# A change to a kernel

A Trainium2 kernel in raw Bass. Each change is traced through the code before it is run; then its result is given, and at the end why.

## The inputs

From the reference program:

~~~python
D_MODEL = 2048
BATCH = 1
SEQ = 256
DEPTH = 1
PLE_DIM = 256
ATTN_HEADS = 16
ATTN_KV_HEADS = 4
ATTN_HEAD_DIM = 64
ATTN_GROUP = ATTN_HEADS // ATTN_KV_HEADS
ATTN_Q_WIDTH = ATTN_HEADS * ATTN_HEAD_DIM
ATTN_KV_WIDTH = ATTN_KV_HEADS * ATTN_HEAD_DIM
WINDOW = 128
ATTN_BLOCK = 128
ROPE_THETA = 10000.0
HGRN_WIDTH = D_MODEL // 2
HGRN_EXPAND = 128
HGRN_HEADS = HGRN_WIDTH // HGRN_EXPAND
HGRN_DK = HGRN_EXPAND
HGRN_DV = HGRN_WIDTH // HGRN_HEADS
HGRN_CHUNK = 64
D_FF = ((8 * D_MODEL + 3 * 256 - 1) // (3 * 256)) * 256
RMS_EPS = 1e-6
IN_SIZES = (ATTN_Q_WIDTH, ATTN_KV_WIDTH, ATTN_KV_WIDTH,
            HGRN_HEADS * HGRN_DK, HGRN_HEADS * HGRN_DK, HGRN_HEADS * HGRN_DV, HGRN_HEADS * HGRN_DV,
            D_MODEL, D_MODEL)
IN_WIDTH = sum(IN_SIZES)
DEPTH_2 = 2
D_FOURIER = D_MODEL // 2
FOURIER_GROUPS = 8
FOURIER_GROUP_DIM = D_FOURIER // FOURIER_GROUPS
V_HEAD_DIM = 128
D_ATTN = D_MODEL // 2
N_HEADS = D_ATTN // V_HEAD_DIM
QK_NOPE_DIM = 128
def setup_inputs(seed=0):
    out = dict(first_inputs(seed))
    for name, value in second_inputs(seed + 1).items():
        if name != "x":
            out[name + "_2"] = value
    return out
def setup_inputs(seed=0):
    import zlib
    import numpy as np
    out = dict(_drawn_inputs(seed))
    spreads = {}
    factors = {'attn_sinks': 3.077,
     'hgrn_gnorm': 3.795,
     'g_mix_post': 3.887,
     'g_ffn_pre': 3.934,
     'g_ffn_post': 5.387,
     'g_ple_pre': 8.0,
     'g_ple_post': 5.672,
     'b_ada_2': 8.0,
     'q_norm_2': 8.0,
     'w_q_b_2': 4.884,
     'kv_norm_2': 8.0}
    for name, (base, spread) in spreads.items():
        noise = np.random.default_rng([zlib.crc32(name.encode()), seed]).standard_normal(out[name].shape)
        drawn = base * np.exp(spread * noise) if base else spread * noise
        out[name] = __import__('jax').numpy.asarray(drawn.astype(out[name].dtype))
    for name, factor in factors.items():
        out[name] = (out[name] * factor).astype(out[name].dtype)
    return out
~~~

## The kernel

This version passes the check below. Parts that the changes do not touch are left out, as marked.

~~~python
from contextlib import ExitStack
from collections import deque
import numpy as np
import concourse.bass as bass
from concourse import mybir
F32 = mybir.dt.float32
F32R = mybir.dt.float32r
I32 = mybir.dt.int32
ALU = mybir.AluOpType
ACTF = mybir.ActivationFunctionType
AX = mybir.AxisListType
P = 128
D = 2048
DFF = 5632
NRAW = 4
NSPL = 4
LEAD = 3
SLACK = 4.5
EPS = 1e-6
MAGIC = 12582912.0
ALPHA = 4.0 ** 0.25
# ... lines 22 to 28 left out
K_IF = K_HM + 64 * len(LEVELS)
K_MH = K_IF + 32
K_N = K_MH + 4
# ... lines 32 to 43 left out
    half = 32
# ... lines 45 to 49 left out
    cs = np.concatenate([np.cos(ang) * sc, np.sin(ang) * sc], axis=1).astype(np.float32)
    cs = np.ascontiguousarray(cs[:, [*range(129), *range(256, 385)]])
# ... lines 52 to 68 left out
    for p0, p1 in FPARTS:
# ... lines 70 to 98 left out
    first, last = spans[0], spans[-1]
    units = sum(blocks[n][3] // 2 for n in range(first, last + 1)) - 12
    done, seen = 0, 0
# ... lines 102 to 110 left out
def program(nc, A, out):
    es = ExitStack()
    with es:
# ... lines 114 to 117 left out
        CST = sb("cst", [P, K_N])
        COLS = sb("cols", [P, 80])
        BCOL = sb("bcol", [P, 96])
        MOD = sb("mod", [P, 96])
        ROPE = sb("rope", [P, 2, 2, 2, 32])
        ST = sb("st", [P, 256])
        RAW = sb("raw", [P, NRAW, 1024])
        WH = sb("wh", [P, NSPL, 1024], F32R)
        WL = sb("wl", [P, NSPL, 1024], F32R)
# ... lines 127 to 131 left out
        BANK = [es.enter_context(nc.psum_tensor(f"bank{i}", [P, 512], F32)) for i in range(8)]
# ... lines 133 to 151 left out
        def put(eng, f, waits, sig=True, cost=0.1):
            flat = flatten(waits)
            end = max([clock[eng]] + [at_[w] + 0.1 for w in flat if w in at_]) + cost
            clock[eng] = end
            tok = None
            if sig:
                count[eng] += 1
                tok = (esem[eng], count[eng])
                at_[tok] = end + 0.15
            queue[eng].append((f, flat, esem[eng] if sig else None, 1))
            return tok
        def dma(eng, dst, src, s, waits):
            flat = flatten(waits)
            if s not in dsem:
                dsem[s] = [sem(f"d_{s}"), 0]
            dsem[s][1] += 16
            queue[eng].append((lambda e: e.dma_start(dst, src), flat, dsem[s][0], 16))
            clock["dma"] = max([clock["dma"]] + [at_[w] for w in flat if w in at_]) + size(dst) * 4 * dst.shape[0] / 360e3
            tok = (dsem[s][0], dsem[s][1])
            at_[tok] = clock["dma"] + 2.0
            return tok
        def now():
            return [(esem[n], count[n]) for n in esem if count[n]]
        def vcost(eng, ap):
            return 0.1 + size(ap) * (0.0025 if eng == "pool" else 0.00105)
        def mm(o, l, r, start, stop_, *w, sig=False, skip=False):
            return put("pe", lambda e: e.matmul(o, l, r, start=start, stop=stop_, skip_group_check=skip), w, sig,
                       size(r) / 2400.0 * (4 if r.dtype == F32 else 1) + 0.003)
        IDN = CST[:, K_ID:K_ID + P]
        ONES = CST[:, K_ONE:K_ONE + P]
        def tr(o, i, *w, sig=False, idn=None):
            idn = IDN if idn is None else idn
            return put("pe", lambda e: e.transpose(o, i, idn), w, sig, 0.12)
        def act(o, i, f, *w, scale=1.0, bias=None, accum=None):
            def g(e):
                k = {}
                if bias is not None:
                    k["bias"] = bias
                if accum is not None:
                    k["accum_out"] = accum
                return e.activation(o, i, f, scale=scale, **k)
            return put("act", g, w, cost=0.2 + size(o) / 1250.0)
        def tt(o, a, b, op, *w, eng="dve"):
            return put(eng, lambda e: e.tensor_tensor(o, a, b, op), w, cost=vcost(eng, o))
        def ts(o, a, s1, s2, op0, op1, *w, eng="dve"):
            if op1 is None:
                return put(eng, lambda e: e.tensor_scalar(o, a, s1, None, op0), w, cost=vcost(eng, o))
            return put(eng, lambda e: e.tensor_scalar(o, a, s1, s2, op0, op1), w, cost=vcost(eng, o))
        def stt(o, a, s, b, op0, op1, *w):
            return put("dve", lambda e: e.scalar_tensor_tensor(out=o, in0=a, scalar=s, in1=b, op0=op0, op1=op1), w,
                       cost=vcost("dve", o))
        def cp(o, i, *w, eng="dve"):
            if eng == "act":
                return act(o, i, ACTF.Copy, *w)
            return put(eng, lambda e: e.tensor_copy(o, i), w, cost=vcost(eng, o))
        def red(o, i, op, *w, negate=False):
            return put("dve", lambda e: e.tensor_reduce(o, i, AX.X, op, negate=negate), w, cost=vcost("dve", i))
        def kb(off, size):
            return AR[:, off * 256:(off + size) * 256]
# ... lines 211 to 249 left out
        acc_free = [[], []]
        free = deque([4, 5, 6, 7])
        bank_rel = {n: [] for n in range(4, 8)}
        def give(n, tok):
            bank_rel[n] = [tok]
            free.append(n)
        chain = deque()
        sides = []
# ... lines 258 to 268 left out
        def banks(n, *toks):
            yield from ready(*toks)
            while len(free) < n:
                yield
            return [free.popleft() for _ in range(n)]
# ... lines 274 to 294 left out
        def until(cond):
            n = 0
            while not cond():
                force[0] = n > 0
                step_all(cond)
                n += 1
                assert n < 5000, "stuck"
            force[0] = False
        def idle():
            until(lambda: not chain and not sides)
        CS = kb(48, 4)[:, 0:2 * 258].rearrange("p (k n) -> p k n", k=2)
# ... lines 306 to 317 stand in the diff
                        (bk,) = yield from banks(1, t_c)
                        t = mm(BANK[bk][:, :], CC[:, s * P:(s + 1) * P], WF[:, g:g + 4, :].rearrange("p g n -> p (g n)"),
                               True, True, t_c, bank_rel[bk], sig=True)
                        yield
                        t = cp(AB[:, s, g:g + 4, :].rearrange("p g n -> p (g n)"), BANK[bk][:, :], t, rel, eng="act")
# ... lines 323 to 334 stand in the diff
        t_cst = dma("sp", CST[:, K_ID:K_ID + P], A["k_cst"][:, K_ID:K_ID + P], "cst", [])
        STG = kb(2, 1)[0:16, 0:128]
        t_stg = dma("sp", STG, A["g_mix_pre"].rearrange("a (r c) -> (a r) c", c=P), "stg", [])
        t_x = [dma("sp", X0[:, :, 0:512], xd[:, :, 0:512], "x0", [])]
        STK, STB = kb(0, 1)[:, 0:128], kb(0, 1)[:, 128:256]
        rows = [("g_mix_pre", 0, 16), ("g_ffn_pre", 0, 16), ("g_ple_pre", 0, 16), ("c_2", 0, 16),
                ("q_norm_2", 0, 4), ("q_norm_2", 1, 4), ("kv_norm_2", 0, 2), ("kv_norm_2", 1, 2)]
        col, at = {}, 0
# ... lines 343 to 347 left out
        NSTK = at
# ... lines 349 to 357 left out
        LBR = kb(32, 8).rearrange("p (a n) -> p a n", a=2)
# ... lines 359 to 368 left out
        for k in A:
            if k.startswith("w_") and k.endswith("_2") and k != "w_fmix_2":
                for l in range(2):
                    WORK[f"{k}@{l}"] = A[k][l]
            elif k.startswith("w_") and k != "w_fmix_2":
                WORK[k] = A[k][0]
        blocks = plan()
        stream = stream_of(blocks)
        where = [n for n, it in enumerate(stream) if it[0] == "g"]
# ... lines 378 to 384 stand in the diff
        ada_n = [0]
        mod_tok = {}
        t_ccol = [None]
        def ada_reduce(l, c, buf, tok):
            o = MOD[:, 48 * l + 8 * c:48 * l + 8 * c + 8]
            for h in range(2):
                (bk,) = yield from banks(1, tok)
                for j in range(4):
                    t = tr(BANK[bk][:, j * P:(j + 1) * P], ADA[buf][:, (4 * h + j) * P:(4 * h + j + 1) * P],
# ... lines 394 to 403 left out
        def take_item():
            i = ptr[0]
            ptr[0] += 1
            it = stream[i]
            slot = i % NRAW
            rel = raw_rel[i - NRAW] if i >= NRAW else None
            if it[0] == "g":
                _, bn, k = it
                _, wn, row0, nk, n0, nw = blocks[bn]
                kk = min(2, nk - k)
# ... lines 414 to 424 stand in the diff
                _, l, c, k = it
                src = WORK[f"w_ada_2@{l}"][k * P:(k + 1) * P, c * 1024:(c + 1) * 1024]
                raw = RAW[:, slot, :]
                t = dma("sp", raw, src, f"w{slot}", [rel])
                buf = (ada_n[0] // 16) % 2
                cc = CCOL[:, k:k + 1]
                if k == 0:
                    assert ada_n[0] < 32 or ada_rel[buf] is not None
                    tl = ts(ADA[buf], raw, cc, None, ALU.mult, None, t, t_ccol[0], ada_rel[buf])
                    ada_rel[buf] = None
                else:
                    tl = stt(ADA[buf], raw, cc, ADA[buf], ALU.mult, ALU.add, t, ada_prev[0])
                ada_prev[0] = tl
                raw_rel.append(tl)
                ada_n[0] += 1
                if k == 15:
                    sides.append(ada_reduce(l, c, buf, tl))
# ... lines 442 to 448 stand in the diff
            bi[0] += 1
# ... lines 450 to 488 stand in the diff
            parts = []
            for k0 in range(0, len(kts), 2):
                kk = kts[k0:k0 + 2]
                if not parts:
                    (bk,) = yield from banks(1, toks)
                elif free:
                    (bk,) = yield from banks(1)
                else:
                    for z in parts:
                        put_split(*z)
                    parts = []
                    (bk,) = yield from banks(1)
                b = BANK[bk]
                for q in range(len(kk)):
                    for m in range(2):
                        f = q == 0 and m == 0
                        t = tr(b[:, q * 256 + m * P:q * 256 + (m + 1) * P],
                               nat[:, m, (k0 + q) * P:(k0 + q + 1) * P],
                               toks if f else None, bank_rel[bk] if f else None,
                               sig=(q == len(kk) - 1 and m == 1))
                if res is not None:
                    res["pe"] = t
                parts.append((bk, t, dst, kk, k0, scale, bias, tmp, tmp_rel))
            yield
            for z in parts:
                put_split(*z)
            yield
        def put_split(bk, t, dst, kk, k0, scale, bias, tmp, tmp_rel):
# ... lines 517 to 520 left out
            ps = BANK[bk][:, 0:n * 256].rearrange("p (k t) -> p k t", k=n)
            if bias is not None:
                T = tmp[(k0 // 2) % 2]
# ... lines 524 to 531 left out
                T = T.rearrange("p (k t) -> p k t", k=2)[:, 0:n, :]
                th = act(hi, T, ACTF.Copy, t, wr)
                tl = tt(lo, T, hi.bitcast(F32), ALU.subtract, th, wr)
                tmp_rel[(k0 // 2) % 2] = tl
            elif scale is not None:
                for q in range(n):
                    th = act(hi[:, q, :], ps[:, q, :], ACTF.Copy, t, wr, scale=scale[k0 + q])
                for q in range(n):
                    tl = stt(lo[:, q, :], ps[:, q, :], scale[k0 + q], hi[:, q, :].bitcast(F32),
                             ALU.mult, ALU.subtract, th)
                give(bk, tl)
            else:
                th = act(hi, ps, ACTF.Copy, t, wr)
                tl = tt(lo, ps, hi.bitcast(F32), ALU.subtract, th)
# ... lines 546 to 551 stand in the diff
                       cost=0.6)
        def rstd_of(ss, n, *w):
            m = ss.shape[1]
            s, r = stat(m), stat(m)
            t = red(s, ss, ALU.add, *w)
            t = ts(s, s, 1.0 / n, EPS, ALU.mult, ALU.add, t)
            t = tt(r, s, CST[:, K_MH:K_MH + m], ALU.pow, t, eng="pool")
            return r, t
        JUNK = kb(58, 2)
        junk = {"a": None}
        def square_sum(src, accum, *w):
            n = src.shape[-1]
            o = JUNK[:, 0:n]
            junk["a"] = act(o, src, ACTF.Square, *w, junk["a"], accum=accum)
            return junk["a"]
        t_id = t_cst
        def cols_gen():
# ... lines 569 to 574 left out
            t1 = cp(COLS[:, 0:NSTK], BANK[bk][:, 0:NSTK], t)
# ... lines 576 to 580 left out
        def cols_of(name, l=0):
            o = col[name, l]
            return [COLS[:, o + i:o + i + 1] for i in range(min(16, NSTK - o))]
        GM = ST[:, 0:16]
        bk = free.popleft()
# ... lines 586 to 597 left out
        for _ in x_part(0, {}):
# ... lines 599 to 617 left out
        SS = ST[:, 224:232].rearrange("p (m c) -> p m c", m=2)
        R1 = COLS[:, 76:78]
        NR1 = COLS[:, 78:80]
        first = {}
# ... lines 622 to 689 left out
        TA = kb(40, 4).rearrange("p (m n) -> p m n", m=2)
# ... lines 691 to 756 left out
        def attention(half):
            S = kb(72 + 8 * half, 4).rearrange("p (h k) -> p h k", h=4)
# ... lines 759 to 864 left out
        def tpose(src, toks, dsts, rd, eng, scale=None, rel=None):
# ... lines 866 to 945 left out
        def hgrn(b):
            E = kb(64 + 4 * b, 4)
            S = kb(72 + 4 * b, 4).rearrange("p (h m t) -> p h m t", h=4, m=2)
# ... lines 949 to 1042 left out
            SQ = S.rearrange("p h m t -> p (h m t)")
# ... lines 1044 to 1074 left out
        XR = kb(64, 16).rearrange("p (m n) -> p m n", m=2)
        ph3 = now()
        t_x2 = [dma("pool", XR[:, m, :], xd[:, m, :], f"xr{m}", [ph3]) for m in range(2)]
# ... lines 1078 to 1102 left out
        YR = kb(16, 16).rearrange("p (m n) -> p m n", m=2)
        GR = kb(32, 8)
        row_rel = [ph3]
        y_tok = {}
        def ev_post(acc, tok, done, n, t_row):
            rel = now() if n == 0 else None
            for m in range(2):
                t1 = square_sum(acc[m][:, :], SS[:, m, n:n + 1], tok, rel)
                t = tt(YR[:, m, n * 512:(n + 1) * 512], acc[m][:, :], GR[:, n * 512:(n + 1) * 512], ALU.mult,
                       tok, t1, t_row, rel)
            done(t)
            y_tok[n] = [t, t1]
            yield
        def residual(dst, scale, x_tok, nxt):
            while len([k for k in y_tok if isinstance(k, int)]) < 4:
                yield
            tks = [t for n in range(4) for t in y_tok[n]]
# ... lines 1120 to 1137 stand in the diff
                nxt[n] = t
            add(0)
# ... lines 1140 to 1152 stand in the diff
            r2, t = rstd_of(SS, D, t)
            nxt["r"] = cp(R1, r2, t, nxt["y_rd"])
        def row_load(name, l, place, key, rel):
            return dma("pool", place, A[name][l:l + 1, :].partition_broadcast(P).rearrange("p a n -> p (a n)"),
                       key, [rel])
# ... lines 1158 to 1179 stand in the diff
            yield
        def ev_up(acc, tok, done, c, kt0):
            for m in range(2):
                t = stt(U_[c % 2][:, m, :], acc[m][:, :], R1[:, m:m + 1], G_[c % 2][:, m, :], ALU.mult,
                        ALU.mult, tok, gk[c], u_free[c % 2], frel)
            done(t)
            g_free[c % 2] = [t]
            yield
# ... lines 1188 to 1196 stand in the diff
                    t = cp(YR[:, m, cs], acc[m][:, :], tok, frel, eng="act")
            elif part == 1:
# ... lines 1199 to 1212 stand in the diff
            ya[n] = t
            done(t)
            yield
        for part, (p0, p1) in enumerate(FPARTS):
# ... lines 1217 to 1236 stand in the diff
                t = cp(E_[:, m, n * 512:(n + 1) * 512], acc[m][:, :], tok, eng="act")
            e_tok[n] = t
            done(t)
# ... lines 1240 to 1249 stand in the diff
            done(t)
            yield
            cs = slice(n * 512, (n + 1) * 512)
            for m in range(2):
                t1 = tt(YR[:, m, cs], G[:, m, :], E_[:, m, cs], ALU.mult, t, e_tok[n], prel)
            yield
            for m in range(2):
                t = square_sum(YR[:, m, cs], SS[:, m, n:n + 1], t1)
# ... lines 1258 to 1311 stand in the diff
                for m in range(2):
                    t = cp(FY[:, m, n * 512:(n + 1) * 512], acc[m][:, :], tok, x_tok, eng="act")
                tk["u", n] = t
                done(t)
                yield
            def fourier():
                cu_rel = [x_tok, x_tok]
                while ("u", 1) not in tk or "ab" not in tk:
                    yield
                for g2 in range(4):
                    for g in (2 * g2, 2 * g2 + 1):
# ... lines 1323 to 1329 stand in the diff
                        cp(cu[:, :, 0, :], ps[:, :, 0:P], t, cu_rel[g % 2], eng="act")
                        cp(cu[:, 0, 1, :], ps[:, 0, P:0:-1], t, cu_rel[g % 2], eng="act")
                        t = act(cu[:, 1, 1, :], ps[:, 1, P:0:-1], ACTF.Copy, t, cu_rel[g % 2], scale=-1.0)
                        give(bk, t)
                        tc = t
                        yield
                    (bk,) = yield from banks(1, tc)
                    for g in (2 * g2, 2 * g2 + 1):
                        for m in range(2):
                            o = BANK[bk][:, (m * 2 + g % 2) * P:(m * 2 + g % 2 + 1) * P]
                            for s in range(2):
                                t = mm(o, CU[g % 2][:, s * 256 + m * P:s * 256 + (m + 1) * P], AB[:, s, g, :],
                                       s == 0, s == 1, [tc, tk["ab"]], bank_rel[bk],
                                       sig=(g % 2 == 1 and m == 1 and s == 1))
# ... lines 1344 to 1351 left out
            KR = [kb(24, 1), kb(11, 1)]
# ... lines 1353 to 1476 left out
            def mla(half):
# ... lines 1478 to 1480 left out
                for j in range(4):
# ... lines 1482 to 1509 left out
                    rel = [tp]
# ... lines 1511 to 1515 left out
                    for i in range(2):
                        h = 2 * j + i
                        for k in range(2):
                            tp = mm(BANK[bk][:, i * P:(i + 1) * P], PT[:, (2 * i + k) * P:(2 * i + k + 1) * P],
                                    VN[:, k, h * P:(h + 1) * P], k == 0, k == 1, [t, tk["v", j]], bank_rel[bk],
                                    sig=(i == 1 and k == 1))
# ... lines 1522 to 1526 left out
                    give(bk, t)
                    tk["ya", n, j] = t
                    yield
            s2 = [0]
            def stat2(n):
# ... lines 1532 to 1539 stand in the diff
            def note():
                while "fy" not in tk:
                    yield
                tk["fy_now"] = now()
            sides.append(note())
            zrel = [None]
            def ev_zf(acc, tok, done, n):
                while "fy_now" not in tk:
# ... lines 1548 to 1600 left out
            late = {}
            y_tk = {}
            def ev_o(acc, tok, done, n):
# ... lines 1604 to 1606 left out
                for m in range(2):
                    t = tt(Z[:, m, cs], acc[m][:, :], GW[:, cs], ALU.mult, tok, tk["gw"], tk["za_done"])
                done(t)
                for m in range(2):
                    t = stt(Z[:, m, cs], XR[:, m, cs], ALPHA, Z[:, m, cs], ALU.mult, ALU.add, t)
                for m in range(2):
                    t = put("dve", lambda e, m=m, n=n, cs=cs: e.bn_stats(BNS[:, m, n, :], Z[:, m, cs]), [t])
                y_tk[n] = t
                yield
            def note2():
# ... lines 1617 to 1659 stand in the diff
        "g_ffn_post", "g_ple_pre", "w_ple_gate", "w_ple_proj", "g_ple_post", "c_2", "positions_2",
        "w_ada_2", "b_ada_2", "w_in_2", "q_norm_2", "w_q_b_2", "kv_norm_2", "w_kv_b_2", "w_fmix_2",
        "w_out_2", "ln_g_2", "ln_b_2"]
def kernel(**inputs):
    import concourse.bacc as bacc
# ... lines 1665 to 1677 left out
~~~

## The check

Each version is built for the chip and then run in the instruction-level simulator with its race detector on. The run must end, and the outputs must be finite and agree with the reference within bounds. A version can fail by a data race, a semaphore race, a deadlock, NaN or inf, wrong values, a read of memory that it has not written, or a refusal by the build. The simulator fills memory that was never written with NaN and refuses most reads of bytes that still belong to an earlier tile.

## Change 1, to the kernel above

~~~diff
--- before.py
+++ after.py
@@ -306,12 +306,12 @@
         CC = kb(52, 1)
         WF = kb(53, 4).rearrange("p (g n) -> p g n", g=8)
         AB = kb(80, 8).rearrange("p (s g n) -> p s g n", s=2, g=8)
-        def prefetch(l, rel):
+        def prefetch(l, rel, tk):
             q = "pool" if l else "act"
             dma(q, CS, A["k_cs"].rearrange("(k p) n -> p k n", p=P), f"fc{l}", [rel])
             dma(q, CC, A["k_cc"], f"fc{l}", [rel])
             t_c = dma(q, WF, A["w_fmix_2"][l].rearrange("g c d -> c g d"), f"fc{l}", [rel])
-            tk = {"c": t_c}
+            tk["c"] = t_c
             def mixes():
                 for s in range(2):
                     for g in (0, 4):
@@ -323,12 +323,22 @@
                         give(bk, t)
                 tk["ab"] = t
             sides.append(mixes())
-            return tk
         class Split:
             def __init__(self, hi, lo):
                 self.hi, self.lo = hi, lo
                 self.tok = [None] * 16
                 self.read = [None] * 16
+                self.half = [[None, None] for _ in range(16)]
+                self.lent = [False] * 4
+            def need(self, kt, ms):
+                if len(ms) == 1 and self.half[kt][ms[0]] is not None:
+                    return self.half[kt][ms[0]]
+                return self.tok[kt]
+            def put(self, kts, m, tok):
+                for k in kts:
+                    self.half[k][m] = tok
+                    if None not in self.half[k]:
+                        self.tok[k] = list(self.half[k])
         H, Y = Split(HH, HL), Split(AH, AL)
         X0 = kb(72, 16).rearrange("p (m n) -> p m n", m=2)
         xd = A["x"].rearrange("b (m p) d -> p (b m) d", p=P)
@@ -378,7 +388,23 @@
         ptr = [0]
         raw_rel = []
         split_tok = []
-        unit_tok = []
+        slots = deque((WH[:, i, :], WL[:, i, :], None, None) for i in range(NSPL))
+        unit_slot = []
+        def lend(op, end):
+            for i in range(4):
+                op.lent[i] = True
+                ks = slice(4 * i, 4 * i + 4)
+                slots.append((op.hi[:, ks, :].rearrange("p k t -> p (k t)"), op.lo[:, ks, :].rearrange("p k t -> p (k t)"),
+                              [op.read[k] for k in range(4 * i, 4 * i + 4)], (op, i, end)))
+        def release(g, t):
+            wh, wl, _, lent = unit_slot[g]
+            if lent is None or g < lent[2] - 4:
+                slots.append((wh, wl, [t], lent))
+            else:
+                op, i, _ = lent
+                op.lent[i] = False
+                for k in range(4 * i, 4 * i + 4):
+                    op.read[k] = t
         ADA = [kb(80, 4), kb(84, 4)]
         ada_rel = [None, None]
         ada_prev = [None]
@@ -414,11 +440,11 @@
                 src = WORK[wn][row0 + k * P:row0 + (k + kk) * P, n0:n0 + nw].rearrange("(c p) n -> p c n", p=P)
                 raw = RAW[:, slot, 0:kk * nw]
                 t = dma("sp", raw.rearrange("p (c n) -> p c n", c=kk), src, f"w{slot}", [rel])
-                g = len(split_tok)
-                s = g % NSPL
-                prev = unit_tok[g - NSPL] if g >= NSPL else None
-                th = act(WH[:, s, 0:kk * nw], raw, ACTF.Copy, t, prev)
-                tl = tt(WL[:, s, 0:kk * nw], raw, WH[:, s, 0:kk * nw].bitcast(F32), ALU.subtract, th)
+                sl = slots.popleft()
+                wh, wl = sl[0][:, 0:kk * nw], sl[1][:, 0:kk * nw]
+                th = act(wh, raw, ACTF.Copy, t, sl[2])
+                tl = tt(wl, raw, wh.bitcast(F32), ALU.subtract, th, sl[2])
+                unit_slot.append(sl)
                 raw_rel.append(tl)
                 split_tok.append(tl)
             else:
@@ -442,7 +468,7 @@
         gu = [0]
         bi = [0]
         CCOL = COLS[:, 48:64]
-        def block(name, operand, kts, evac, *args, early=None):
+        def block(name, operand, kts, evac, *args, early=None, split=None, borrow=None):
             nm, wn, row0, nk, n0, nw = blocks[bi[0]]
             assert nm == name and nk == len(kts), (nm, name, nk)
             a = bi[0] % 2
@@ -450,39 +476,55 @@
             until(lambda: acc_free[a] is not None)
             rel, acc_free[a] = acc_free[a], None
             acc = (BANK[2 * a], BANK[2 * a + 1])
-            until(lambda: operand.tok[kts[0]] is not None)
+            nu = (nk + 1) // 2
+            g0 = gu[0]
+            if borrow is not None:
+                lend(*borrow(g0))
+            if split is None:
+                order = [(u, (0, 1)) for u in range(nu)]
+            else:
+                order = [(u, (m,)) for m in range(2) for u in range(nu)]
+            part = []
+            def done(tok):
+                part.append(tok)
+                if len(part) == (2 if split == "last" else 1):
+                    acc_free[a] = list(part)
             t = None
-            for u in range(0, nk, 2):
-                kk = min(2, nk - u)
-                g = gu[0]
-                lim = where[min(g + LEAD, len(where) - 1)]
-                while ptr[0] <= lim:
+            for at, (u, ms) in enumerate(order):
+                g = g0 + u
+                kk = min(2, nk - 2 * u)
+                n = 0
+                while ptr[0] < len(stream) and slots and (n < 2 or len(unit_slot) <= g):
+                    n += stream[ptr[0]][0] == "g"
                     take_item()
                 for q in range(kk):
-                    kt = kts[u + q]
-                    until(lambda: operand.tok[kt] is not None)
-                    s = g % NSPL
-                    wh = WH[:, s, q * nw:(q + 1) * nw]
-                    wl = WL[:, s, q * nw:(q + 1) * nw]
-                    for m in range(2):
+                    kt = kts[2 * u + q]
+                    until(lambda: operand.need(kt, ms) is not None)
+                    wh = unit_slot[g][0][:, q * nw:(q + 1) * nw]
+                    wl = unit_slot[g][1][:, q * nw:(q + 1) * nw]
+                    for m in ms:
                         o = acc[m][:, 0:nw]
                         hi = operand.hi[:, kt, m * P:(m + 1) * P]
                         lo = operand.lo[:, kt, m * P:(m + 1) * P]
                         f = u + q == 0
-                        e = u + q == nk - 1
-                        mm(o, hi, wh, f, False, operand.tok[kt], split_tok[g], rel if f else None)
+                        e = 2 * u + q == nk - 1
+                        mm(o, hi, wh, f, False, operand.need(kt, ms), split_tok[g], rel if f else None)
                         mm(o, hi, wl, False, False)
-                        t = mm(o, lo, wh, False, e, sig=(q == kk - 1 and m == 1))
-                unit_tok.append(t)
-                for q in range(kk):
-                    operand.read[kts[u + q]] = t
-                gu[0] += 1
+                        t = mm(o, lo, wh, False, e, sig=(q == kk - 1 and m == ms[-1]))
+                if 1 in ms:
+                    release(g, t)
+                    for q in range(kk):
+                        operand.read[kts[2 * u + q]] = t
+                gu[0] = min(g0 + at + 1, g0 + nu)
+                if split == "last" and at == nu - 1:
+                    chain.append(evac(acc, t, done, 0, *args))
                 step_all()
-            def done(tok):
-                acc_free[a] = [tok]
             if early is not None:
                 quick.append(early(acc, t, done, *args))
-            (sides if name == "pproj" else chain).append(evac(acc, t, done, *args))
+            if split == "last":
+                chain.append(evac(acc, t, done, 1, *args))
+            elif evac is not None:
+                (sides if name == "pproj" else chain).append(evac(acc, t, done, *args))
         def tr_split(nat, toks, dst, kts, scale=None, bias=None, tmp=None, tmp_rel=None, res=None):
             if not isinstance(toks, list):
                 toks = [toks]
@@ -546,6 +588,39 @@
                 give(bk, tl)
             for k in kk:
                 dst.tok[k] = tl
+        def tr_half(nat, toks, dst, kts, m, scale, bias=None, tmp=None, tmp_rel=None, res=None):
+            n = len(kts)
+            (bk,) = yield from banks(1, toks)
+            for q in range(n):
+                t = tr(BANK[bk][:, q * P:(q + 1) * P], nat[:, q * P:(q + 1) * P], toks if q == 0 else None,
+                       bank_rel[bk] if q == 0 else None, sig=(q == n - 1))
+            if res is not None:
+                res["pe"] = t
+            yield
+            while any(dst.lent[k // 4] for k in kts):
+                yield
+            wr = [dst.read[k] for k in kts]
+            hi = dst.hi[:, kts[0]:kts[0] + n, m * P:(m + 1) * P]
+            lo = dst.lo[:, kts[0]:kts[0] + n, m * P:(m + 1) * P]
+            ps = BANK[bk][:, 0:n * P].rearrange("p (k t) -> p k t", k=n)
+            if bias is None:
+                for q in range(n):
+                    th = act(hi[:, q, :], ps[:, q, :], ACTF.Copy, t, wr, scale=scale[q])
+                for q in range(n):
+                    tl = stt(lo[:, q, :], ps[:, q, :], scale[q], hi[:, q, :].bitcast(F32), ALU.mult, ALU.subtract, th)
+                give(bk, tl)
+            else:
+                T = tmp.rearrange("p (k t) -> p k t", k=n)
+                tm = []
+                for q in range(n):
+                    tm.append(act(T[:, q, :], ps[:, q, :], ACTF.Identity, t, tmp_rel.get(id(tmp)), scale=scale[q],
+                                  bias=bias[q]))
+                give(bk, tm[-1])
+                th = act(hi, T, ACTF.Copy, tm, wr)
+                tl = tt(lo, T, hi.bitcast(F32), ALU.subtract, th, wr)
+                tmp_rel[id(tmp)] = tl
+            dst.put(kts, m, tl)
+            yield
         BNS = ST[:, 96:144].rearrange("p (m c s) -> p m c s", m=2, c=4)
         def bn_stats(m, c, src, *w):
             return put("dve", lambda e: e.bn_stats(BNS[:, m, c, :], src[:, m, c * 512:(c + 1) * 512]), w,
@@ -1120,18 +1195,6 @@
             r, t_r = rstd_of(SS, D, tks)
             def add(n):
                 cs = slice(n * 512, (n + 1) * 512)
-                if scale is None:
-                    t1 = act(YR[:, 1, cs], YR[:, 1, cs], ACTF.Copy, t_r, tks, scale=r[:, 1:2])
-                    t1 = tt(XR[:, 1, cs], YR[:, 1, cs], XR[:, 1, cs], ALU.add, t1, x_tok, eng="pool")
-                    t = stt(XR[:, 0, cs], YR[:, 0, cs], r[:, 0:1], XR[:, 0, cs], ALU.mult, ALU.add,
-                            t_r, tks, x_tok)
-                    nxt[n] = [t, t1]
-                    bn_stats(0, n, XR, t)
-                    if n:
-                        bn_stats(1, n - 1, XR, nxt[n - 1])
-                    if n == 3:
-                        nxt["bn"] = bn_stats(1, n, XR, t1)
-                    return
                 for m in range(2):
                     t = stt(XR[:, m, cs], YR[:, m, cs], r[:, m:m + 1], XR[:, m, cs], ALU.mult, ALU.add,
                             t_r, tks, x_tok)
@@ -1140,13 +1203,11 @@
             for n in range(4):
                 if n < 3:
                     add(n + 1)
-                if scale is not None:
-                    yield from tr_split(XR[:, :, n * 512:(n + 1) * 512], nxt[n], dst,
-                                        list(range(4 * n, 4 * n + 4)), scale=scale[4 * n:4 * n + 4])
+                yield from tr_split(XR[:, :, n * 512:(n + 1) * 512], nxt[n], dst,
+                                    list(range(4 * n, 4 * n + 4)), scale=scale[4 * n:4 * n + 4])
             y_tok.clear()
             nxt["y_rd"] = now()
-            if scale is None:
-                return
+            nxt["row"] = row_load("g_ple_post", 0, GR, "row", nxt["y_rd"])
             for m in range(2):
                 for n in range(4):
                     t = square_sum(XR[:, m, n * 512:(n + 1) * 512], SS[:, m, n:n + 1], nxt[n], t_r)
@@ -1158,22 +1219,58 @@
         def clear(op):
             for k in range(16):
                 op.tok[k] = None
+                op.half[k] = [None, None]
+        ALL = list(range(16))
+        def last_of(op, units):
+            return lambda g0: (op, g0 + units)
         t_row = row_load("g_mix_post", 0, GR, "row", ph3)
-        for n in range(4):
-            block("wo", H, list(range(16)), ev_post, n, t_row)
+        nx = {}
+        def ev_post_last(acc, tok, done, m, t_row, scale, x_tok):
+            cs = slice(3 * 512, 4 * 512)
+            t1 = square_sum(acc[m][:, :], SS[:, m, 3:4], tok)
+            t = tt(YR[:, m, cs], acc[m][:, :], GR[:, cs], ALU.mult, tok, t1, t_row)
+            done(t)
+            yield
+            tks = [z for n in range(3) for z in y_tok[n]] + [t, t1]
+            r, t_r = rstd_of(SS[:, m:m + 1, :], D, tks)
+            ta = {}
+            def add(n):
+                c2 = slice(n * 512, (n + 1) * 512)
+                ta[n] = stt(XR[:, m, c2], YR[:, m, c2], r, XR[:, m, c2], ALU.mult, ALU.add, t_r, tks, x_tok)
+            add(0)
+            yield
+            for n in range(4):
+                if n < 3:
+                    add(n + 1)
+                yield from tr_half(XR[:, m, n * 512:(n + 1) * 512], ta[n], Y, ALL[4 * n:4 * n + 4], m,
+                                   scale[4 * n:4 * n + 4])
+            nx["ta", m] = ta[3]
+            if m == 0:
+                return
+            y_tok.clear()
+            nx["y_rd"] = now()
+            nx["row"] = row_load("g_ffn_post", 0, GR, "row", nx["y_rd"])
+            for m in range(2):
+                for n in range(4):
+                    t = square_sum(XR[:, m, n * 512:(n + 1) * 512], SS[:, m, n:n + 1], nx["ta", m], t_r)
+                    yield
+            r2, t = rstd_of(SS, D, t)
+            nx["r"] = cp(R1, r2, t, nx["y_rd"])
+        for n in range(3):
+            block("wo", H, ALL, ev_post, n, t_row, borrow=last_of(Y, 16) if n == 2 else None)
         clear(Y)
-        nx = {}
-        chain.append(residual(Y, cols_of("g_ffn_pre"), t_x2, nx))
-        until(lambda: "r" in nx)
+        block("wo", H, ALL, ev_post_last, t_row, cols_of("g_ffn_pre"), t_x2, split="last")
         G_ = [kb(0, 4).rearrange("p (m n) -> p m n", m=2), kb(4, 4).rearrange("p (m n) -> p m n", m=2)]
         U_ = [kb(8, 4).rearrange("p (m n) -> p m n", m=2), kb(12, 4).rearrange("p (m n) -> p m n", m=2)]
         E_ = kb(40, 16).rearrange("p (m n) -> p m n", m=2)
         gk = {}
         g_free, u_free = [[], []], [[], []]
-        frel = nx["y_rd"]
+        frel = []
         def ev_gate(acc, tok, done, c):
-            for m in range(2):
-                t = act(G_[c % 2][:, m, :], acc[m][:, :], ACTF.Silu, tok, g_free[c % 2], frel,
+            if c == 0:
+                frel.extend(nx["y_rd"])
+            for m in range(2):
+                t = act(G_[c % 2][:, m, :], acc[m][:, :], ACTF.Silu, tok, g_free[c % 2], frel, nx["r"],
                         scale=R1[:, m:m + 1])
             gk[c] = t
             done(t)
@@ -1188,9 +1285,16 @@
             res = {}
             yield from tr_split(U_[c % 2], t, H, list(range(kt0, kt0 + 4)), res=res)
             u_free[c % 2] = [res["pe"]]
-        t_row = row_load("g_ffn_post", 0, GR, "row", nx["y_rd"])
         ya = {}
-        def ev_down(acc, tok, done, n, part, t_row):
+        def out_down(acc, tok, done, n, part):
+            cs = slice(n * 512, (n + 1) * 512)
+            while n not in ya:
+                yield
+            for m in range(2):
+                t = tt(YR[:, m, cs], acc[m][:, :], YR[:, m, cs], ALU.add, tok, ya[n])
+            done(t)
+            y_tok["s", n] = t
+        def ev_down(acc, tok, done, n, part):
             cs = slice(n * 512, (n + 1) * 512)
             if part == 0:
                 for m in range(2):
@@ -1199,14 +1303,13 @@
                 for m in range(2):
                     t = tt(YR[:, m, cs], acc[m][:, :], YR[:, m, cs], ALU.add, tok, ya[n])
             else:
-                for m in range(2):
-                    t = tt(YR[:, m, cs], acc[m][:, :], YR[:, m, cs], ALU.add, tok, ya[n])
-                done(t)
-                yield
+                while ("s", n) not in y_tok:
+                    yield
+                t = y_tok["s", n]
                 for m in range(2):
                     t = square_sum(YR[:, m, cs], SS[:, m, n:n + 1], t)
                 for m in range(2):
-                    t1 = tt(YR[:, m, cs], YR[:, m, cs], GR[:, cs], ALU.mult, t, t_row,
+                    t1 = tt(YR[:, m, cs], YR[:, m, cs], GR[:, cs], ALU.mult, t, nx["row"],
                             eng="dve" if n == 3 else "pool")
                 y_tok[n] = [t, t1]
                 return
@@ -1217,20 +1320,23 @@
             for k in range(0, 4 * (p1 - p0)):
                 H.tok[k] = None
             for c in range(p0, p1):
-                block("gate", Y, list(range(16)), ev_gate, c)
+                if c == 0:
+                    block("gate", Y, ALL, ev_gate, c, split="first", borrow=last_of(H, 8))
+                else:
+                    block("gate", Y, ALL, ev_gate, c)
                 block("up", Y, list(range(16)), ev_up, c, 4 * (c - p0))
             if part == 2:
                 PN = kb(56, 2).rearrange("p (m n) -> p m n", m=2)
-                t_p = dma("pool", PN, A["p"][0, 0].rearrange("(m p) n -> p m n", p=P), "pn", [frel])
+                t_p = dma("pool", PN, A["p"][0, 0].rearrange("(m p) n -> p m n", p=P), "pn", [list(frel)])
                 clear_k = [14, 15]
                 for k in clear_k:
                     H.tok[k] = None
                 chain.append(tr_split(PN, t_p, H, clear_k))
             for n in range(4):
-                block("down", H, list(range(4 * (p1 - p0))), ev_down, n, part, t_row)
+                block("down", H, list(range(4 * (p1 - p0))), ev_down, n, part, early=out_down if part == 2 else None)
         clear(Y)
-        nx = {}
-        chain.append(residual(Y, cols_of("g_ple_pre"), None, nx))
+        nf = {}
+        chain.append(residual(Y, cols_of("g_ple_pre"), None, nf))
         e_tok = {}
         def ev_p(acc, tok, done, n):
             for m in range(2):
@@ -1240,10 +1346,11 @@
             yield
         for n in range(4):
             block("pproj", H, [14, 15], ev_p, n)
-        until(lambda: "r" in nx and len(e_tok) == 4)
-        t_row = row_load("g_ple_post", 0, GR, "row", nx["y_rd"])
-        prel, t_rp = nx["y_rd"], nx["r"]
+        until(lambda: len(e_tok) == 4)
         def ev_pg(acc, tok, done, n):
+            while "r" not in nf:
+                yield
+            prel, t_rp, t_row = nf["y_rd"], nf["r"], nf["row"]
             G = G_[n % 2]
             for m in range(2):
                 t = act(G[:, m, :], acc[m][:, :], ACTF.Sigmoid, tok, t_rp, prel, scale=R1[:, m:m + 1])
@@ -1258,54 +1365,70 @@
             for m in range(2):
                 t1 = tt(YR[:, m, cs], YR[:, m, cs], GR[:, cs], ALU.mult, t, t_row, eng="dve" if n == 3 else "pool")
             y_tok[n] = [t, t1]
-        for n in range(4):
-            block("pgate", Y, list(range(16)), ev_pg, n)
-        until(lambda: len(y_tok) == 4)
-        p_tok = now()
-        nx = {}
-        chain.append(residual(None, None, None, nx))
-        until(lambda: not chain)
-        mix = prefetch(0, p_tok)
-        def layer(l, bn_tok, tk):
-            x_tok = now()
-            t_c = tk["c"]
-            MV = ST[:, 144:148].rearrange("p (m s) -> p m s", m=2)
-            LR, NM, VE = ST[:, 148:150], ST[:, 150:152], ST[:, 152:154]
-            def ln_of(t):
-                for m in range(2):
-                    t = put("dve", lambda e, m=m: e.bn_aggr(MV[:, m, :], BNS[:, m, :, :].rearrange("p c s -> p (c s)")), [t])
-                t = ts(VE, MV[:, :, 1], EPS, None, ALU.add, None, t)
-                t = tt(LR, VE, CST[:, K_MH:K_MH + 2], ALU.pow, t, eng="pool")
-                return stt(NM, MV[:, :, 0], -1.0, LR, ALU.mult, ALU.mult, t)
-            sh = [MOD[:, 48 * l + i:48 * l + i + 1] for i in range(16)]
-            sc1 = [MOD[:, 48 * l + 16 + i:48 * l + 17 + i] for i in range(16)]
-            until(lambda: (l, 5) in mod_tok)
-            t_mod = [mod_tok[l, c] for c in range(6)]
-            TX = [kb(0, 4).rearrange("p (m n) -> p m n", m=2), kb(4, 4).rearrange("p (m n) -> p m n", m=2)]
-            TT2 = [kb(8, 2), kb(10, 2)]
-            tmp_rel = {}
-            def pre():
-                t = ln_of(bn_tok)
-                rd = [x_tok, x_tok]
-                tn = {}
-                def norm(n):
-                    cs = slice(n * 512, (n + 1) * 512)
-                    tn[n] = [act(TX[n % 2][:, 0, :], XR[:, 0, cs], ACTF.Identity, t, rd[n % 2],
-                                 scale=LR[:, 0:1], bias=NM[:, 0:1]),
-                             ts(TX[n % 2][:, 1, :], XR[:, 1, cs], LR[:, 1:2], NM[:, 1:2], ALU.mult, ALU.add,
-                                t, rd[n % 2], eng="pool")]
-                norm(0)
-                for n in range(4):
-                    if n < 3:
-                        norm(n + 1)
-                    res = {}
-                    yield from tr_split(TX[n % 2], tn[n] + t_mod + x_tok, H, list(range(4 * n, 4 * n + 4)),
-                                        scale=sc1[4 * n:4 * n + 4], bias=sh[4 * n:4 * n + 4], tmp=TT2,
-                                        tmp_rel=tmp_rel, res=res)
-                    rd[n % 2] = [res["pe"]]
-            clear(H)
+        MV = ST[:, 192:196].rearrange("p (m s) -> p m s", m=2)
+        VE = ST[:, 196:198]
+        TX = [kb(12, 2), kb(14, 2)]
+        TT2 = [kb(8, 2), kb(10, 2)]
+        def ln_half(m, LR, *t):
+            t = put("dve", lambda e: e.bn_aggr(MV[:, m, :], BNS[:, m, :, :].rearrange("p c s -> p (c s)")), t)
+            t = ts(VE[:, m:m + 1], MV[:, m, 1:2], EPS, None, ALU.add, None, t)
+            return tt(LR, VE[:, m:m + 1], CST[:, K_MH:K_MH + 1], ALU.pow, t, eng="pool")
+        LN2 = [(ST[:, 198 + m:199 + m], ST[:, 200 + m:201 + m]) for m in range(2)]
+        tx_rel = {}
+        def pre_half(l, m, rel, *t):
+            LR, NM = LN2[m]
+            t = ln_half(m, LR, *t)
+            t = stt(NM, MV[:, m, 0:1], -1.0, LR, ALU.mult, ALU.mult, t)
+            t_mod = [mod_tok[l, c] for c in range(4)]
+            tn = {}
+            def norm(n):
+                tn[n] = act(TX[n % 2], XR[:, m, n * 512:(n + 1) * 512], ACTF.Identity, t, rel, tx_rel.get(n % 2),
+                            scale=LR, bias=NM)
+            norm(0)
+            for n in range(4):
+                if n < 3:
+                    norm(n + 1)
+                res = {}
+                yield from tr_half(TX[n % 2], [tn[n], t_mod], H, ALL[4 * n:4 * n + 4], m,
+                                   [MOD[:, 48 * l + 16 + i:48 * l + 17 + i] for i in range(4 * n, 4 * n + 4)],
+                                   [MOD[:, 48 * l + i:48 * l + i + 1] for i in range(4 * n, 4 * n + 4)],
+                                   TT2[n % 2], tx_rel, res)
+                tx_rel[n % 2] = res["pe"]
+        mixd = [{}, {}]
+        def ev_pg_last(acc, tok, done, m):
+            prel, t_rp, t_row = nf["y_rd"], nf["r"], nf["row"]
+            G = G_[1]
+            cs = slice(3 * 512, 4 * 512)
+            t = act(G[:, m, :], acc[m][:, :], ACTF.Sigmoid, tok, t_rp, prel, scale=R1[:, m:m + 1])
+            done(t)
+            t = tt(YR[:, m, cs], G[:, m, :], E_[:, m, cs], ALU.mult, t, e_tok[3], prel)
+            t1 = square_sum(YR[:, m, cs], SS[:, m, 3:4], t)
+            t = tt(YR[:, m, cs], YR[:, m, cs], GR[:, cs], ALU.mult, t1, t_row)
+            yield
+            tks = [z for n in range(3) for z in y_tok[n]] + [t, t1]
+            r, t_r = rstd_of(SS[:, m:m + 1, :], D, tks)
+            for n in range(4):
+                c2 = slice(n * 512, (n + 1) * 512)
+                t = stt(XR[:, m, c2], YR[:, m, c2], r, XR[:, m, c2], ALU.mult, ALU.add, t_r, tks)
+                t = bn_stats(m, n, XR, t)
+                yield
+            if m:
+                prefetch(0, now(), mixd[0])
+            yield from pre_half(0, m, prel, t)
+        for n in range(3):
+            block("pgate", Y, ALL, ev_pg, n, borrow=last_of(H, 16) if n == 2 else None)
+        until(lambda: (0, 5) in mod_tok)
+        clear(H)
+        block("pgate", Y, ALL, ev_pg_last, split="last")
+        def layer(l, tk):
+            x_tok, t_mod = [], []
+            def begin():
+                x_tok.extend(now())
+                t_mod.extend(mod_tok[l, c] for c in range(6))
+                return
+                yield
             clear(Y)
-            chain.append(pre())
+            chain.append(begin())
             FY = kb(12, 8).rearrange("p (m n) -> p m n", m=2)
             CU = [kb(37, 2), kb(39, 2)]
             def ev_u(acc, tok, done, n):
@@ -1323,7 +1446,7 @@
                         (bk,) = yield from banks(1, tk["u", 0], tk["u", 1])
                         for k in range(2):
                             t = mm(BANK[bk][:, 0:258], FY[:, k, g * P:(g + 1) * P], CS[:, k, :], k == 0, k == 1,
-                                   [tk["u", 0], tk["u", 1], t_c], bank_rel[bk], sig=(k == 1))
+                                   [tk["u", 0], tk["u", 1], tk["c"]], bank_rel[bk], sig=(k == 1))
                         yield
                         cu = CU[g % 2].rearrange("p (s h n) -> p s h n", s=2, h=2)
                         ps = BANK[bk][:, 0:258].rearrange("p (s n) -> p s n", s=2)
@@ -1532,8 +1655,8 @@
                 o = s2[0]
                 s2[0] = (o + n) % 24
                 return ST[:, 166 + o:166 + o + n]
-            for n in range(2):
-                block("u", H, list(range(16)), ev_u, n)
+            block("u", H, ALL, ev_u, 0, split="first", borrow=last_of(Y, 8))
+            block("u", H, ALL, ev_u, 1)
             block("cq", H, list(range(16)), ev_cq)
             x_pre = [now()]
             block("ckv", H, list(range(16)), ev_ckv)
@@ -1617,43 +1740,39 @@
                 tk["za_done"] = now()
                 late["g"] = row_load("ln_g_2", l, LG, "rowg", tk["za_done"])
                 late["b"] = row_load("ln_b_2", l, LB, "rowb", tk["za_done"])
-                late["mix"] = prefetch(1, tk["za_done"]) if l == 0 else None
+                if l == 0:
+                    prefetch(1, tk["za_done"], mixd[1])
                 return
                 yield
             chain.append(note2())
-            for n in range(4):
-                block("wo2", Y, list(range(16)), ev_o, n)
-            until(lambda: not chain)
-            t0 = ln_of(y_tk[3])
             od = out.rearrange("b (m p) d -> p (b m) d", p=P)
-            tn = {}
-            def norm(n):
-                for m in (0, 1):
-                    cs = slice(n * 512, (n + 1) * 512)
-                    tn[n, m] = act(Z[:, m, cs], Z[:, m, cs], ACTF.Identity, t0, scale=LR[:, m:m + 1],
-                                   bias=NM[:, m:m + 1])
-            norm(0)
-            for n in range(4):
-                cs = slice(n * 512, (n + 1) * 512)
-                if n < 3:
-                    norm(n + 1)
-                for m in (1, 0):
-                    e = "pool" if m and n < 3 - l else "dve"
-                    t = tt(Z[:, m, cs], Z[:, m, cs], LG[:, cs], ALU.mult, tn[n, m], late["g"], eng=e)
-                    tn[n, m] = tt(XR[:, m, cs], Z[:, m, cs], LB[:, cs], ALU.add, t, late["b"],
-                                  eng="pool" if m and n == 3 and l == 0 else e)
-                if l == 1:
-                    for m in (0, 1):
-                        dma("sp", od[:, m, cs], XR[:, m, cs], "out", [tn[n, m]])
-                elif n:
-                    for m in (0, 1):
-                        t = bn_stats(m, n - 1, XR, tn[n - 1, m])
-            if l == 0:
-                for m in (0, 1):
-                    t = bn_stats(m, 3, XR, tn[3, m])
-            return t, late["mix"]
-        mix = layer(0, nx["bn"], mix)
-        layer(1, mix[0], mix[1])
+            def ev_o_last(acc, tok, done, m):
+                cs = slice(3 * 512, 4 * 512)
+                t = tt(Z[:, m, cs], acc[m][:, :], GW[:, cs], ALU.mult, tok, tk["gw"], tk["za_done"])
+                done(t)
+                t = stt(Z[:, m, cs], XR[:, m, cs], ALPHA, Z[:, m, cs], ALU.mult, ALU.add, t)
+                t = put("dve", lambda e: e.bn_stats(BNS[:, m, 3, :], Z[:, m, cs]), [t], cost=0.6)
+                LR = ST[:, 202 + m:203 + m]
+                t = ln_half(m, LR, t, [y_tk[n] for n in range(3)])
+                yield
+                for n in range(4):
+                    c2 = slice(n * 512, (n + 1) * 512)
+                    t1 = stt(Z[:, m, c2], Z[:, m, c2], MV[:, m, 0:1], LG[:, c2], ALU.subtract, ALU.mult, t, late["g"])
+                    t1 = stt(XR[:, m, c2], Z[:, m, c2], LR, LB[:, c2], ALU.mult, ALU.add, t1, late["b"])
+                    if l == 0:
+                        t1 = bn_stats(m, n, XR, t1)
+                    else:
+                        dma("sp", od[:, m, c2], XR[:, m, c2], "out", [t1])
+                    yield
+                if l == 0:
+                    yield from pre_half(1, m, tk["za_done"], t1)
+            for n in range(3):
+                block("wo2", Y, ALL, ev_o, n, borrow=last_of(H, 16) if n == 2 else None)
+            clear(H)
+            block("wo2", Y, ALL, ev_o_last, split="last")
+        layer(0, mixd[0])
+        layer(1, mixd[1])
+        idle()
         finish()
 _INS = ["x", "p", "positions", "g_mix_pre", "w_in", "attn_sinks", "hgrn_lb_logits", "hgrn_gnorm",
         "w_attn_branch", "w_hgrn_branch", "w_out", "g_mix_post", "g_ffn_pre", "w_gate_up", "w_down",
~~~

### Trace

**Step 1. Inventory.**
- `prefetch`: fills a passed `tk`; CS, CC, WF, AB.
- `Split`: gains `half`, `lent`, `need`, `put`.
- `slots`, `lend`, `release`: WH/WL slots become a FIFO that can also hold 1024-column pieces of an operand's `hi`/`lo`.
- `take_item`: pops a slot.
- `block`: `split` runs the m=0 pass, then the m=1 pass; `borrow`; new `done`.
- `tr_half`: one-half transpose through one bank.
- `residual`: loses its `scale is None` branch and issues a row load.
- `ev_post_last`, `ev_gate`, `out_down`, `ev_down`: new evacuation order, `frel` filled late.
- `pre_half`, `ev_pg_last`: XR, BNS, MV=ST 192:196, VE, LN2=ST 198..201, TX=kb(12..16), TT2=kb(8..12).
- `layer`: `begin`, `tk["c"]`, split `u`.
- `ev_o_last`: Z, LG, LB, XR, LR=ST 202..203, `out` DMAs; `idle()` at the end.

**Step 2. Is `prefetch` published before it is read?** `mixd[0]` gets "c" in the m=1 `ev_pg_last`. `fourier` reads `tk["c"]` only after `("u", 1)` is in `tk`. CS..WF overlap E_ (kb 40..56). E_'s last read, in `ev_pg_last` m=1, is issued before the `now()` passed as `rel`. The three `fc` DMAs are waited at their full total.

**Step 3. `need` with stale halves.** Initially `half` is `[None, None]`, so `wo`'s last block falls back to `tok` of H. `clear` resets both fields. Y for `pgate` comes through `tr_split` after `clear(Y)`, so the fallback applies again. Gate c=0 and `u` get their halves from `put`. Whole-block users wait for `tok`, a list of both halves. H before the layers never had a `put`.

**Step 4. Can the slot FIFO leave a lent piece holding a unit that needs the same operand?** Take `wo` n=2 with g0=0 relative. Units 0,1,2 are in S0,S1,S2, and S3 is free. `lend` gives [S3,L0,L1,L2,L3].
- at 0: 3→S3, 4→L0; S0 released.
- at 1: 5→L1, 6→L2. at 2: 7→L3, 8→S0. at 3: 9→S1, 10→S2.
- at 4: 11→S3; L0 released, 4 < 16-4, so it is appended again. at 5..7: 12→L0, 13→L1, 14→L2.
- Last block at 0: 15→L3.

All eight units 8..15 are held, and the m=0 pass needs no more. Second pass: S0..S3 are released and take gate's 16..19. Units 12..15 fail `g < lent[2] - 4`, so Y's pieces go back with `op.read[k] = t`. No gate unit sits in Y. `tr_half` yields while `dst.lent` is set and computes `wr` afterwards, so it sees the new read token.

**Step 5. Gate c=0 with H lent, end g0+8.** S0..S3 hold units 0..3, and L0..L3 take 4..7. The second pass reissues S0..S3 and returns 4..7. H is whole before `ev_up` writes it, and its `read` tokens are renewed. The `u` block with Y is the same shape. `pgate` and `wo2` n=2 repeat Step 4, since a normal block starts with one free slot.

**Step 6. First write into a lent piece.** `th` and `tl` both wait `sl[2]`, the list of `op.read` tokens. These are matmul completions, and the matmuls had waited on the writers. On reuse `sl[2]` is `[t]`, the last signalled matmul of the unit. The unsignalled ones precede it; the Trainium skill states on its TensorE page that matmuls complete in program order.

**Step 7. Flags and signals.** `f = u + q == 0` is true only for u=0, q=0, once for each m. `e = 2 * u + q == nk - 1` is true at u=7, q=1. `sig` fires on `ms[-1]`, so every single-half unit yields a token. The m=0 evacuation gets the token of unit 7, first pass. It reads BANK[2a] while TensorE writes BANK[2a+1]; the PSUM page's collision rule concerns one bank, so these are apart.

**Step 8. `done`.** For "last", `acc_free` appears only after two tokens, and the next user's starting matmul of each m waits both. For `down` part 2 only `out_down` calls it. `ya[n]` there is part 1's value: the gate and up blocks between reuse the accumulators, which forces those evacuations first. `("s", n)` keys are ignored by the `isinstance(k, int)` count.

**Step 9. `ev_post_last`.** ScalarE squares PSUM, then VectorE's `tt` waits `t1`. `rstd_of` on a `[P,1,4]` view gives `[P,1]`. The later squares overwrite SS after waiting `nx["ta", m]`, behind the reductions on VectorE. R1 is copied after `nx["y_rd"]`. `ev_gate` waits `nx["r"]`, and `frel` is extended on its first run; `ev_up` comes behind. This assumes the chain runs its head first; `step_all` is left out. The old `until` is replaced by that order.

**Step 10. `tr_half`.** Four 128-column transposes fill one 512-column bank. Without bias, VectorE's `stt` waits `th`, the last ScalarE read, so the two never share the bank at once. With bias only ScalarE reads it before `give`. T is rewritten after `tmp_rel`, the VectorE read.

**Step 11. `until(lambda: (0, 5) in mod_tok)` now stands before the last `pgate`. Can it stick?** `until` takes no stream items. The ADA items are spread over the span less 12 units. If it ends with `pgate`, the last lies within n=2 and is taken in time. The span itself is left out. Layer 1's tokens lost their own wait, but a whole layer lies between.

**Step 12. `ev_pg_last`.** G_[1] was last read by VectorE at n=1. ScalarE's later `square_sum` waited that chain, and ScalarE is FIFO. TX avoids G_, and U_ is dead after `prel`. The TX write waits `rel` and the previous `res["pe"]`. H's half 1 is written while PE reads half 0: columns 128..255 against 0..127.

**Step 13. `layer`.** `x_tok` starts empty and is filled by `begin` ahead of `ev_u`. `cu_rel` holds the list itself. FY (kb 12..20) overlaps TX and YR, and `ev_u` waits the filled list. Left-out lines that read `x_tok` while the function is being set up cannot be judged.

**Step 14. `ev_o_last`.** (Z−mean)·LG, then ·LR + LB, equals the old formula. MV is rewritten only by the next `ln_half` of that m, which waits `t1`, a token of a later VectorE instruction than these reads. LR comes from GpSimd in SBUF, and the first `stt` waits its token. BNS rows of m are overwritten after `bn_aggr`. Z's address is left out, so kb(8..16) against Z rests on unseen lines. `idle()` drains the chain before `finish()`.

**Step 15. ST columns.** 192..203 lie between the `stat2` ring at 166 and SS at 224. The range of `stat` and the ring's wrap are left out.

**Step 16. Weighing.** No printed line yields a fault. The riskiest new access is the weight split written into Y or H. It is closed by `[op.read[k] for k in range(4 * i, 4 * i + 4)]` on entry and, where `tr_half` writes next, by `while any(dst.lent[k // 4] for k in kts)` on return; for H at gate c=0 and Y at `u`, by the return inside the block, as in Step 5. What remains are unseen lines: aliases of Z and ST, and early uses of `x_tok`. A race there is the likeliest alternative. The forecast is a pass.

Verdict before the run: it passes the check (chance of passing: 72 in 100).

### Result

The version passed the check. It also gave the right result on a Trainium2 chip.

## Why change 1 passed

A near version failed with a data race:

~~~text
RaceCondition: Single-core race (core 0)
WRITE(cols) without proper synchronization with prior op READ(cols) which is Activation instruction #460, but this WRITE is only synchronized with Activation instructions through #459.
Prior Instruction I-3099 : ACT Activation wait:S[s_dve]>=638 out=[dt.float32@arena_set:[[22528, 128], [1, 512]]] in=[dt.float32@bank2_set:[[512, 128], [1, 512]], 0, dt.float32@cols_set+76:[[80, 128], [1, 1]], 0] func=ActivationFunctionType.Silu  update:S[s_act]++1
Current Instruction I-6645 : DVE TensorCopy wait:S[s_pool]>=18 out=[dt.float32@cols_set+76:[[80, 128], [1, 2]]] in=[dt.float32@st_set+30:[[256, 128], [1, 2]]]  update:S[s_dve]++1
~~~

From that version to this one:

~~~diff
--- before.py
+++ after.py
@@ -1271,5 +1271,5 @@
                 frel.extend(nx["y_rd"])
             for m in range(2):
-                t = act(G_[c % 2][:, m, :], acc[m][:, :], ACTF.Silu, tok, g_free[c % 2], frel,
+                t = act(G_[c % 2][:, m, :], acc[m][:, :], ACTF.Silu, tok, g_free[c % 2], frel, nx["r"],
                         scale=R1[:, m:m + 1])
             gk[c] = t
~~~

The weakest place is R1. In the printed `ev_post_last`, the m=1 pass issues `nx["r"] = cp(R1, r2, t, nx["y_rd"])` on VectorE, and the first gate Silu reads `R1[:, m:m+1]` on ScalarE. `frel` holds `nx["y_rd"]`, a `now()` taken before that copy, so it cannot cover it. Only `nx["r"]` in the wait list of `act` in `ev_gate` orders the read after the write.

The near version differs in that wait alone. Its message shows ScalarE #460, a Silu at arena offset 0 (G_[0], m=0) reading `cols_set+76`, which is R1, after `s_dve>=638`. The write is a VectorE copy into the same two columns from `st_set+30`, ordered only after ScalarE #459. The message gives no token, but this is most likely the copy behind `nx["r"]`. The Silu could then read an older R1; such a run on a chip is not run.

The rule comes from code and message: a reader on another engine must be ordered after the writer, here by the writer's token or a later one from that engine, waited for directly or through another engine's token. Before the change, `until(lambda: "r" in nx)` emitted the copy before any gate block. It ordered emission only; later VectorE weight-split tokens waited by the gate matmuls likely covered the copy. Removing it made the explicit wait necessary.

The trace in hindsight. The forecast was right. Step 9 decided it: "`ev_gate` waits `nx["r"]`" is the very wait missing in the near version, though Step 16 ranked the lent weight slots as riskier. The unit walk in Step 4 recounts correctly: units 8 to 15 occupy S0, S1, S2, S3, L0, L1, L2, L3.
Step 3 is false in "H before the layers never had a `put`": `pre_half(0, ...)` inside `ev_pg_last` puts H before `layer(0, mixd[0])`; `clear(H)` precedes it, so nothing breaks.
Step 15 is false in that the ring's wrap is left out: the diff prints it as `s2[0] = (o + n) % 24`, so a slice starts at column 189 or lower; the range of `stat` is still unseen.
Steps 9, 11, 13, 14 and 15 rested partly on left-out lines: `step_all`, the ADA span, early `x_tok` uses, Z's address, `stat`. The pass settles these doubts for this build.

To carry over. When a blocking `until` before a consumer block is removed, check that each cross-engine read of a value it guarded waits for the writer's own token or one that covers it, since an earlier `now()` list does not cover a later write.
